# A change to a kernel

A Trainium2 kernel in Tile for eight cores. Each change is traced through the code before it is run; then its result is given, and at the end why.

## The inputs

From the reference program:

~~~python
D_MODEL = 2048
BATCH = 1
SEQ = 256
DEPTH = 2
N_MIXERS = 2
N_ATTN_LAYERS = (DEPTH + 1) // 2
N_CONV_LAYERS = DEPTH // 2
HEAD_DIM = 128
N_HEADS = D_MODEL // HEAD_DIM
N_KV_HEADS = 4
N_REP = N_HEADS // N_KV_HEADS
IDX_HEADS = 16
IDX_DIM = 64
TOPK_MAX = 256
Q_BLOCK = 128
CONV_WIDTH = 3
FFN_HIDDEN = int(math.ceil(8 * D_MODEL / 3 / 256) * 256)
ROPE_THETA = 10000.0
RMS_EPS = 1e-6
Q_COLS = N_HEADS * HEAD_DIM
KV_COLS = N_KV_HEADS * HEAD_DIM
QI_COLS = IDX_HEADS * IDX_DIM
ATTN_IN_COLS = Q_COLS + 2 * KV_COLS + QI_COLS + IDX_DIM + IDX_HEADS
ATTN_SPLITS = (Q_COLS, Q_COLS + KV_COLS, Q_COLS + 2 * KV_COLS,
               Q_COLS + 2 * KV_COLS + QI_COLS, Q_COLS + 2 * KV_COLS + QI_COLS + IDX_DIM)
kernel_name = "hybrid_dsa_shortconv_swiglu"
_drawn_inputs = setup_float32
def setup_float32(seed: int = 0) -> dict:
    key = jax.random.key(0)
    ks = jax.random.split(key, 16)
    f32 = jnp.float32
    def w(k, shape, fan_in):
        return jax.random.normal(k, shape, f32) * (fan_in ** -0.5)
    def gain(k, shape):
        return 1.0 + 0.02 * jax.random.normal(k, shape, f32)
    na, nc = N_ATTN_LAYERS, N_CONV_LAYERS
    return {
        "x": jax.random.normal(ks[0], (BATCH, SEQ, D_MODEL), f32),
        "attn_norm": gain(ks[1], (na, D_MODEL)),
        "attn_w_in": w(ks[2], (na, D_MODEL, ATTN_IN_COLS), D_MODEL),
        "attn_q_norm": gain(ks[3], (na, HEAD_DIM)),
        "attn_k_norm": gain(ks[4], (na, HEAD_DIM)),
        "attn_w_out": w(ks[5], (na, N_HEADS * HEAD_DIM, D_MODEL), N_HEADS * HEAD_DIM),
        "conv_norm": gain(ks[6], (nc, D_MODEL)),
        "conv_w_in": w(ks[7], (nc, D_MODEL, 3 * D_MODEL), D_MODEL),
        "conv_w": w(ks[8], (nc, CONV_WIDTH, D_MODEL), CONV_WIDTH),
        "conv_w_out": w(ks[9], (nc, D_MODEL, D_MODEL), D_MODEL),
        "ffn_norm": gain(ks[10], (DEPTH, D_MODEL)),
        "ffn_w_gate": w(ks[11], (DEPTH, D_MODEL, FFN_HIDDEN), D_MODEL),
        "ffn_w_up": w(ks[12], (DEPTH, D_MODEL, FFN_HIDDEN), D_MODEL),
        "ffn_w_down": w(ks[13], (DEPTH, FFN_HIDDEN, D_MODEL), FFN_HIDDEN),
    }
def setup_float32(seed=0):
    import zlib
    import numpy as np
    out = dict(_drawn_inputs(seed))
    spreads = {}
    factors = {'attn_q_norm': 8.0, 'attn_k_norm': 8.0, 'conv_norm': 2.828, 'ffn_norm': 3.277}
    for name, (base, spread) in spreads.items():
        noise = np.random.default_rng([zlib.crc32(name.encode()), seed]).standard_normal(out[name].shape)
        drawn = base * np.exp(spread * noise) if base else spread * noise
        out[name] = jnp.asarray(drawn.astype(out[name].dtype))
    for name, factor in factors.items():
        out[name] = (out[name] * factor).astype(out[name].dtype)
    return out
def setup_inputs():
    return {k: jnp.asarray(v).astype(jnp.bfloat16) for k, v in setup_float32(0).items()}
~~~

## The kernel

This version passes the check below.

~~~python
import numpy as np
import concourse.bass as bass
from concourse import mybir
BF = mybir.dt.bfloat16
F32 = mybir.dt.float32
ACT = mybir.ActivationFunctionType
OP = mybir.AluOpType
AX = mybir.AxisListType
G8 = [list(range(8))]
ALL = ("core_a", "core_b", "hbm")
NEG = -1.0e30
EPS = 1e-6
def input_shard_spec():
    return {
        "attn_w_out": (None, None, ALL),
        "conv_w": (None, None, ALL),
        "conv_norm": (None, ALL),
        "conv_w_out": (None, None, ALL),
        "ffn_norm": (None, ALL),
        "ffn_w_gate": (None, None, ALL),
        "ffn_w_up": (None, None, ALL),
        "ffn_w_down": (None, ALL, None),
    }
def _tables():
    def cs(dim):
        inv = 1.0 / (np.float32(10000.0) ** (np.arange(0, dim, 2, dtype=np.float32) / np.float32(dim)))
        ang = np.arange(256, dtype=np.float32)[:, None] * inv[None, :].astype(np.float32)
        return np.cos(ang).astype(np.float32), np.sin(ang).astype(np.float32)
    ch, sh = cs(128)
    ci, si = cs(64)
    tab = np.concatenate([ch, sh, ci, -si, si], axis=1)
    return np.ascontiguousarray(tab.reshape(2, 128, 224).transpose(1, 0, 2)).astype(np.float32)
def kernel(tc, ins, outs):
    nc = tc.nc
    out = outs[0]
    sync = mybir.DependencyInfo(mybir.DependencyClass.Sync, mybir.DependencyReason.DATA)
    pid = nc.sync.partition_id()
    pidv = nc.vector.partition_id()
    grp = pid // 2
    wdmas = []
    ncoll = [0]
    def coll(outs_, ins_, pattern, kind, inc=16):
        ncoll[0] += 1
        with tc.collective(replica_groups=G8, shared_outs=[outs_], sems=1, stream=f"c{ncoll[0]}") as cc:
            cc.remote_dma_broadcast_einops(outs_, ins_, remote_sem=cc.sems[0], **{kind: pattern})
            cc.wait_inc(cc.sems[0], inc, acquire=[outs_])
    def wload(dst, src, depth=3):
        d = nc.sync.dma_start(out=dst, in_=src)
        if len(wdmas) >= depth:
            tc.add_manual_dep(d.ins, wdmas[-depth].ins.name, sync, reason="throttle")
        wdmas.append(d)
        return d
    with (
        tc.sbuf_pool(name="const", bufs=1) as cp,
        tc.sbuf_pool(name="wts", bufs=1) as wp,
        tc.sbuf_pool(name="act", bufs=1) as ap,
        tc.psum_pool(name="psum", bufs=1) as pp,
        tc.manual_schedule(engines={mybir.EngineType.PE, mybir.EngineType.Activation, mybir.EngineType.DVE}),
    ):
        def ps(tag, bufs, dtype=F32, name=None):
            n = 512 if dtype == F32 else 1024
            return pp.tile([128, n], dtype, tag=tag, bufs=bufs, name=name or tag)
        tab_d = nc.inline_tensor(_tables(), name="ropetab")
        idn_d = nc.inline_tensor(np.eye(128, dtype=np.float32), name="identity")
        fill = cp.tile([128, 512], BF, name="fill")
        nc.vector.memset(fill[:], 0.0)
        gains = cp.tile([28, 128], BF, name="gains")
        nc.scalar.dma_start(out=gains[0:16, :], in_=ins["attn_norm"][0].rearrange("(k p) -> k p", p=128))
        ident_b = cp.tile([128, 128], BF, name="ident_b")
        ident_f = cp.tile([128, 128], F32, name="ident_f")
        nc.scalar.dma_start(out=ident_f[:], in_=idn_d[:])
        ones_f = cp.tile([128, 128], F32, name="ones_f")
        nc.vector.memset(ones_f[:], 1.0)
        pfill = pp.tile([128, 512], F32, name="pfill")
        def keep_warm(n, after=None):
            for _ in range(n):
                i = nc.tensor.matmul(pfill[:], lhsT=fill[:, 0:128], rhs=fill[:], start=True, stop=True)
                if after is not None:
                    tc.add_manual_dep(i.ins, after.ins.name, sync, reason="pace")
        keep_warm(8)
        caus_b = cp.tile([128, 128], BF, name="caus_b")
        nc.gpsimd.memset(caus_b[:], 0.0)
        nc.gpsimd.affine_select(out=caus_b[:], in_=caus_b[:], pattern=[[-1, 128]], compare_op=OP.is_ge,
                                fill=NEG, base=0, channel_multiplier=1)
        nc.vector.tensor_copy(ident_b[:], ident_f[:])
        mhalf = cp.tile([128, 3], F32, name="mhalf")
        nc.vector.memset(mhalf[:], -0.5)
        warm = cp.tile([128, 4], F32, name="warm")
        nc.scalar.activation(warm[:, 0:3], mhalf[:], ACT.Exp)
        wsend = cp.tile([128, 2], BF, name="wsend")
        nc.vector.memset(wsend[:], 0.0)
        wrecv = cp.tile([128, 8, 2], BF, name="wrecv")
        coll(wrecv[:], wsend[:], "R p f -> S p R f", "repeat")
        gT = cp.tile([128, 28], F32, name="gT")
        agf = gT[:, 0:16]
        fg = gT[:, 16:20].rearrange("p (l j) -> p l j", l=2)
        cg = gT[:, 20:22]
        cwf = gT[:, 22:28].rearrange("p (w j) -> p w j", w=3)
        m_t = [cp.tile([128, 6, 128], BF, name=f"m{t}") for t in range(2)]
        for t in range(2):
            nc.gpsimd.memset(m_t[t][0:64, 5], 0.0)
        wo = wp.tile([128, 16, 256], BF, name="wo")
        def gu_tiles(layer, cs=range(8)):
            return [wp.tile([128, 2, 1472], BF, tag="gu", bufs=8, name=f"gu{layer}_{c}") for c in cs]
        def dn_tiles(layer):
            return [wp.tile([128, 2048], BF, tag="dn", bufs=6, name=f"dn{layer}_{c}") for c in range(6)]
        def load_gu(layer, tiles):
            for c in range(8):
                for o, w in ((768, "ffn_w_up"), (0, "ffn_w_gate")):
                    wload(tiles[c][:, :, o:o + 704], ins[w][layer, c * 256:(c + 1) * 256, :].rearrange("(k p) f -> p k f", p=128))
        def load_dn(layer, tiles):
            for c in range(6):
                r0 = c * 128 if c < 5 else 576
                wload(tiles[c][:], ins["ffn_w_down"][layer, r0:r0 + 128, :])
        xres = ap.tile([128, 2, 256], F32, name="xres")
        def newton_rsqrt(v, n, tagp, pool):
            I32 = mybir.dt.int32
            y = pool.tile([128, n], F32, tag=tagp + "y", bufs=2, name="nry")
            a = pool.tile([128, n], F32, tag=tagp + "a", bufs=2, name="nra")
            hv = pool.tile([128, n], F32, tag=tagp + "h", bufs=2, name="nrh")
            nc.vector.tensor_scalar(y[:].bitcast(I32), v.bitcast(I32), 1, None, OP.logical_shift_right)
            nc.vector.tensor_scalar(y[:].bitcast(I32), y[:].bitcast(I32), -1.0, float(0x5F3759DF - 0x80000000), OP.mult, OP.add)
            nc.vector.tensor_scalar(hv[:], v, 0.5, None, OP.mult)
            for it in range(3):
                nc.vector.scalar_tensor_tensor(a[:], y[:], y[:, 0:1], hv[:], OP.mult, OP.mult)
                nc.vector.scalar_tensor_tensor(y[:], a[:], 1.5, y[:], OP.subtract, OP.mult)
            return y
        def proj_out(w, src, t):
            p = ps("mm", 2)
            for j in range(2):
                for kt in range(16):
                    nc.tensor.matmul(p[:, j * 128:(j + 1) * 128], lhsT=w[:, kt, j * 128:(j + 1) * 128],
                                     rhs=src[:, kt // 2, (kt % 2) * 128:(kt % 2) * 128 + 128],
                                     start=(kt == 0), stop=(kt == 15))
            xr = xres[:, :, t * 128:(t + 1) * 128]
            nc.vector.tensor_tensor(xr, p[:, 0:256].rearrange("p (j f) -> p j f", j=2), xr, OP.add)
        def xsend(gain, t):
            xr = xres[:, :, t * 128:(t + 1) * 128]
            msg = ap.tile([128, 258], BF, tag="msg", bufs=2, name="msg")
            sq = ap.tile([128, 2, 128], F32, tag="sq", bufs=1, name="sq")
            nc.scalar.activation(sq[:], xr, ACT.Square)
            for j in range(2):
                nc.vector.tensor_scalar(msg[:, j * 128:(j + 1) * 128], xr[:, j], gain[:, j:j + 1], None, OP.mult)
            p = ps("tp", 2)
            for j in range(2):
                nc.tensor.matmul(p[:, 0:1], lhsT=sq[:, j], rhs=ones_f[:, 0:1], start=(j == 0), stop=(j == 1))
            nc.vector.tensor_copy(msg[:, 256:257], p[:, 0:1])
            nc.vector.tensor_tensor(msg[:, 257:258], p[:, 0:1], msg[:, 256:257], OP.subtract)
            ev = ap.tile([128, 8, 258], BF, tag="xg", bufs=2, name="xg")
            coll(ev[:], msg[:], "R p f -> S p R f", "repeat")
            return ev
        def xstat(ev):
            ss = ap.tile([128, 1], F32, tag="ss", bufs=2, name="ss")
            nc.vector.tensor_reduce(ss[:], ev[:, :, 256:258], AX.XY, OP.add)
            nc.vector.tensor_scalar(ss[:], ss[:], 1.0 / 2048, EPS, OP.mult, OP.add)
            ry = newton_rsqrt(ss[:], 1, "nc", ap)
            dg = ap.tile([128, 128], F32, tag="dg", bufs=1, name="dg")
            nc.vector.tensor_scalar(dg[:], ident_f[:], ry[:, 0:1], None, OP.mult)
            return dg
        def xbc(dg):
            pb = ps("tp", 2)
            nc.tensor.matmul(pb[:, 0:128], lhsT=ones_f[:], rhs=dg[:], start=True, stop=True)
            rsb = ap.tile([128, 128], F32, tag="rsb", bufs=2, name="rsb")
            nc.vector.tensor_copy(rsb[:], pb[:, 0:128])
            return rsb
        def mmk(p, w_of, ev):
            for kt in range(16):
                nc.tensor.matmul(p, lhsT=w_of(kt), rhs=ev[:, kt // 2, (kt % 2) * 128:(kt % 2) * 128 + 128],
                                 start=(kt == 0), stop=(kt == 15))
        oT = [None, None]
        e = [None, None]
        with tc.sbuf_pool(name="attn", bufs=1) as tp:
            xt = [tp.tile([128, 2048], BF, name=f"xt{t}") for t in range(2)]
            for h in range(2):
                for t in range(2):
                    nc.sync.dma_start(out=xt[t][:, h * 1024:(h + 1) * 1024],
                                      in_=ins["x"][0, t * 128:(t + 1) * 128, h * 1024:(h + 1) * 1024])
            xhi = tp.tile([128, 16, 256], BF, name="xhi")
            xlo = tp.tile([128, 16, 256], BF, name="xlo")
            widx = tp.tile([128, 16, 208], BF, name="widx")
            wqkv = tp.tile([128, 16, 512], BF, name="wqkv")
            wi_r = ins["attn_w_in"][0].rearrange("(k p) c -> p k c", p=128)
            for h in range(2):
                kk = slice(8 * h, 8 * h + 8)
                wload(widx[:, kk, 0:128], wi_r[:, kk, bass.ds(pid * 128 + 3072, 128)], 4)
                wload(widx[:, kk, 128:208], wi_r[:, kk, 4096:4176], 4)
            tabi = tp.tile([128, 2, 96], F32, name="tabi")
            wload(tabi[:], tab_d[:, :, 128:224], 6)
            tabh = tp.tile([128, 2, 128], F32, name="tabh")
            wload(tabh[:], tab_d[:, :, 0:128], 6)
            qkn = tp.tile([128, 2, 128], BF, name="qkn")
            wload(qkn[:, 0], ins["attn_q_norm"][0:1, :].broadcast_to([128, 128]), 6)
            wload(qkn[:, 1], ins["attn_k_norm"][0:1, :].broadcast_to([128, 128]), 6)
            for h in range(2):
                kk = slice(8 * h, 8 * h + 8)
                wload(wqkv[:, kk, 0:256], wi_r[:, kk, bass.ds(pid * 256, 256)], 5)
                wload(wqkv[:, kk, 256:384], wi_r[:, kk, bass.ds(grp * 128 + 2048, 128)], 5)
                wload(wqkv[:, kk, 384:512], wi_r[:, kk, bass.ds(grp * 128 + 2560, 128)], 5)
            xsh = tp.tile([128, 2, 256], BF, name="xsh")
            wload(xsh[:], ins["x"][0][:, bass.ds(pid * 256, 256)].rearrange("(t p) f -> p t f", p=128))
            wload(gains[16:20, :], ins["ffn_norm"].rearrange("l (j p) -> (l j) p", p=128), 4)
            wload(gains[20:22, :], ins["conv_norm"][0].rearrange("(j p) -> j p", p=128), 4)
            wload(gains[22:28, :], ins["conv_w"][0].rearrange("w (j p) -> (w j) p", p=128), 4)
            for h in range(2):
                wload(wo[:, 8 * h:8 * h + 8],
                      ins["attn_w_out"][0, h * 1024:(h + 1) * 1024].rearrange("(k p) f -> p k f", p=128))
            gu0 = gu_tiles(0)
            dn0 = dn_tiles(0)
            load_gu(0, gu0)
            load_dn(0, dn0)
            causal = tp.tile([128, 2, 256], F32, name="causal")
            nc.gpsimd.memset(causal[:], 0.0)
            for t in range(2):
                nc.gpsimd.affine_select(out=causal[:, t], in_=causal[:, t], pattern=[[-1, 256]], compare_op=OP.is_ge,
                                        fill=NEG, base=t * 128, channel_multiplier=1)
            sel = tp.tile([128, 16], F32, name="sel")
            nc.vector.tensor_reduce(sel[:], ident_f[:].rearrange("q (r p) -> q p r", p=16), AX.X, OP.add)
            pg = ps("acc", 3, BF)
            nc.tensor.transpose(pg[:, 0:16], gains[0:16, :], ident_b[0:16, 0:16])
            nc.vector.tensor_copy(gT[:, 0:16], pg[:, 0:16])
            pidx = [ps("acc", 3, name=f"pidx{t}") for t in range(2)]
            ms = tp.tile([128, 2], F32, name="ms")
            rs = tp.tile([128, 2], F32, name="rs")
            msn = tp.tile([128, 2], F32, name="msn")
            emsn = tp.tile([128, 2], F32, name="emsn")
            rsk = tp.tile([16, 2, 128], F32, name="rsk")
            def stats(t):
                nc.scalar.activation(xt[t][:], xt[t][:], ACT.Square, accum_out=ms[:, t:t + 1])
                nc.vector.tensor_scalar(msn[:, t:t + 1], ms[:, t:t + 1], 1.0 / 2048, EPS, OP.mult, OP.add)
                nc.gpsimd.tensor_tensor(rs[:, t:t + 1], msn[:, t:t + 1], mhalf[:, 0:1], OP.pow)
            def stats_row(t):
                nc.vector.tensor_scalar(emsn[:, t:t + 1], msn[:, t:t + 1], EPS, None, OP.mult)
                dg = ap.tile([128, 128], F32, tag="dg", bufs=1, name="dg")
                nc.vector.tensor_scalar(dg[:], ident_f[:], rs[:, t:t + 1], None, OP.mult)
                pb = ps("tp", 2)
                nc.tensor.matmul(pb[0:16, 0:128], lhsT=ones_f[:, 0:16], rhs=dg[:], start=True, stop=True)
                nc.vector.tensor_copy(rsk[:, t], pb[0:16, 0:128])
            def idx_mm(c):
                for kt in range(2 * c, 2 * c + 2):
                    for t in range(2):
                        for i, xs in enumerate((xhi, xlo)):
                            nc.tensor.matmul(pidx[t][:, 0:208], lhsT=xs[:, kt, t * 128:(t + 1) * 128], rhs=widx[:, kt],
                                             start=(kt == 0 and i == 0), stop=(kt == 15 and i == 1))
            def split_t(c):
                p = ps(("tp", "mm")[c % 2], 2, BF)
                pv = p[:, 0:512].rearrange("p (k t f) -> p k t f", k=2, t=2)
                for k in range(2):
                    kt = c * 2 + k
                    for t in range(2):
                        nc.tensor.transpose(pv[:, k, t], xt[t][:, kt * 128:(kt + 1) * 128], ident_b[:])
                for k in range(2):
                    kt = c * 2 + k
                    nc.scalar.activation(xhi[:, kt], p[:, k * 256:(k + 1) * 256], ACT.Copy, scale=agf[:, kt:kt + 1])
                for k in range(2):
                    kt = c * 2 + k
                    nc.vector.scalar_tensor_tensor(xlo[:, kt], p[:, k * 256:(k + 1) * 256], agf[:, kt:kt + 1], xhi[:, kt],
                                                   OP.mult, OP.subtract)
            for c in range(8):
                split_t(c)
                if c >= 3:
                    idx_mm(c - 3)
            for c in range(5, 8):
                idx_mm(c)
            qiT = tp.tile([128, 256], F32, name="qiT")
            kiT = tp.tile([128, 256], F32, name="kiT")
            wis = tp.tile([128, 2, 16], F32, name="wis")
            pqkv = [ps("acc", 3, name=f"pqkv{t}") for t in range(2)]
            qT = tp.tile([128, 2, 256], F32, name="qT")
            kT = tp.tile([128, 256], F32, name="kT")
            vv = tp.tile([128, 2, 128], BF, name="vv")
            wio, sc, rl, sca = [], [], [], []
            for t in range(2):
                n = 128 * (t + 1)
                wio.append(tp.tile([128, 2], F32, name=f"wio{t}"))
                sc.append(tp.tile([128, n], F32, name=f"sc{t}"))
                rl.append(tp.tile([128, 2, n], F32, name=f"rl{t}"))
                sca.append(tp.tile([128, n], F32, name=f"sca{t}"))
            def qkv_mm(t, k0, k1):
                for kt in range(k0, k1):
                    nc.tensor.matmul(pqkv[t][:], lhsT=xhi[:, kt, t * 128:(t + 1) * 128], rhs=wqkv[:, kt],
                                     start=(kt == 0), stop=False, skip_group_check=True)
                    nc.tensor.matmul(pqkv[t][:, 0:384], lhsT=xlo[:, kt, t * 128:(t + 1) * 128], rhs=wqkv[:, kt, 0:384],
                                     start=False, stop=(kt == 15), skip_group_check=True)
            def idx_rope(t):
                ri = tp.tile([128, 3, 64], F32, tag="ri", bufs=2, name="ri")
                r2 = tp.tile([128, 3, 64], F32, tag="r2", bufs=2, name="r2")
                pv = pidx[t][:, 0:192].rearrange("p (h f) -> p h f", h=3)
                cosb = tabi[:, t, 0:32].unsqueeze(1).broadcast_to([128, 6, 32])
                nc.vector.tensor_tensor(ri[:].rearrange("p h (a f) -> p (h a) f", a=2),
                                        pidx[t][:, 0:192].rearrange("p (h f) -> p h f", f=32), cosb, OP.mult)
                nsin = tabi[:, t, 32:64].unsqueeze(1).broadcast_to([128, 3, 32])
                psin = tabi[:, t, 64:96].unsqueeze(1).broadcast_to([128, 3, 32])
                nc.vector.tensor_tensor(r2[:, :, 0:32], pv[:, :, 32:64], nsin, OP.mult)
                nc.vector.tensor_tensor(r2[:, :, 32:64], pv[:, :, 0:32], psin, OP.mult)
                nc.vector.tensor_copy(wis[:, t], pidx[t][:, 192:208])
                nc.vector.tensor_tensor(ri[:], ri[:], r2[:], OP.add)
                rk = tp.tile([128, 2, 64], F32, tag="rk", bufs=2, name="rk")
                nc.vector.tensor_copy(rk[:], ri[:, 2:3].broadcast_to([128, 2, 64]))
                nc.vector.tensor_copy(wio[t][:], wis[:, t, bass.ds(pidv * 2, 2)])
                pt = ps("mm", 2)
                nc.tensor.transpose(pt[:, 0:128], ri[:, 0:2].rearrange("p h f -> p (h f)"), ident_f[:])
                nc.tensor.transpose(pt[:, 128:256], rk[:].rearrange("p h f -> p (h f)"), ident_f[:])
                nc.scalar.copy(qiT[:, t * 128:(t + 1) * 128], pt[:, 0:128])
                nc.vector.tensor_copy(kiT[:, t * 128:(t + 1) * 128], pt[:, 128:256])
            def idx_scores(t):
                n = 128 * (t + 1)
                for h in range(2):
                    pscr = ps("mm", 2)
                    nc.tensor.matmul(pscr[:, 0:n], lhsT=qiT[64 * h:64 * h + 64, t * 128:(t + 1) * 128],
                                     rhs=kiT[64 * h:64 * h + 64, 0:n], start=True, stop=True)
                    nc.scalar.activation(rl[t][:, h], pscr[:, 0:n], ACT.Relu)
                nc.vector.scalar_tensor_tensor(sc[t][:], rl[t][:, 0], wio[t][:, 0:1], causal[:, t, 0:n], OP.mult, OP.add)
                nc.vector.scalar_tensor_tensor(sc[t][:], rl[t][:, 1], wio[t][:, 1:2], sc[t][:], OP.mult, OP.add)
                coll(sca[t][:], sc[t][:], "R (S p) f -> S (R p) f", "rearrange")
            def topk(t):
                n = 128 * (t + 1)
                prs = ps("mm", 2)
                nc.tensor.matmul(prs[0:16, 0:n], lhsT=sel[:], rhs=sca[t][:], start=True, stop=True)
                red = tp.tile([16, n], F32, name=f"red{t}")
                nc.vector.tensor_tensor(red[:], prs[0:16, 0:n], rsk[:, 0:t + 1].rearrange("p a f -> p (a f)"), OP.mult)
                for r in range(8):
                    src = red[:]
                    m8 = tp.tile([16, 8], F32, tag="m8", bufs=2, name="m8")
                    nc.vector.max(m8[:], src)
                    mr = nc.vector.match_replace(red[:], m8[:], src, -3.0e38)
                    if t == 1:
                        keep_warm(2, mr)
                    yield
                mloc = tp.tile([16, n], BF, name=f"mloc{t}")
                nc.vector.tensor_scalar(mloc[:], red[:], -2.0e38, NEG, OP.is_gt, OP.mult)
                mall = tp.tile([128, n], BF, name=f"mall{t}")
                coll(mall[:], mloc[:], "R p f -> S (R p) f", "repeat")
                masks[t] = mall
                yield
            masks = [None, None]
            plvs = [None, None]
            def rope(t):
                n = 128 * (t + 1)
                pq = pqkv[t]
                qss = tp.tile([128, 3], F32, tag="qss", bufs=2, name="qss")
                jq = tp.tile([128, 3, 128], F32, tag="jq", bufs=1, name="jq")
                for h in range(3):
                    nc.scalar.activation(jq[:, h], pq[:, h * 128:(h + 1) * 128], ACT.Square, accum_out=qss[:, h:h + 1])
                rstd = tp.tile([128, 3], F32, tag="rstd", bufs=2, name="rstd")
                nc.vector.tensor_scalar(qss[:], qss[:], 1.0 / 128, emsn[:, t:t + 1], OP.mult, OP.add)
                nc.gpsimd.tensor_tensor(rstd[:], qss[:], mhalf[:], OP.pow)
                rq = tp.tile([128, 3, 2, 64], F32, tag="rq", bufs=2, name="rq")
                r2 = tp.tile([128, 3, 2, 64], F32, tag="rq2", bufs=2, name="rq2")
                pv = pq[:, 0:384].rearrange("p (h a f) -> p h a f", h=3, a=2)
                nc.vector.tensor_tensor(rq[:], pv, gt[:, t, :, 0:2], OP.mult)
                yield
                nc.vector.tensor_tensor(r2[:, :, 0], pv[:, :, 1], gt[:, t, :, 2], OP.mult)
                nc.vector.tensor_tensor(r2[:, :, 1], pv[:, :, 0], gt[:, t, :, 3], OP.mult)
                yield
                nc.vector.tensor_tensor(rq[:], rq[:], r2[:], OP.add)
                rqs = tp.tile([128, 3, 128], F32, tag="rqs", bufs=2, name="rqs")
                for h in range(3):
                    nc.scalar.activation(rqs[:, h], rq[:, h].rearrange("p a f -> p (a f)"), ACT.Copy, scale=rstd[:, h:h + 1])
                nc.scalar.activation(vv[:, t], pq[:, 384:512], ACT.Copy, scale=rs[:, t:t + 1])
                yield
                pt = ps("mm", 2)
                for h in range(3):
                    nc.tensor.transpose(pt[:, h * 128:(h + 1) * 128], rqs[:, h], ident_f[:])
                nc.scalar.copy(kT[:, t * 128:(t + 1) * 128], pt[:, 256:384])
                nc.scalar.copy(qT[:, :, t * 128:(t + 1) * 128], pt[:, 0:256].rearrange("p (h f) -> p h f", h=2))
                pl = ps("acc", 3)
                plv = pl[:].rearrange("p (h f) -> p h f", h=2)
                for h in range(2):
                    nc.tensor.matmul(plv[:, h, 0:n], lhsT=qT[:, h, t * 128:(t + 1) * 128], rhs=kT[:, 0:n],
                                     start=(h == 0), stop=False, skip_group_check=True)
                    nc.tensor.matmul(plv[:, h, t * 128:n], lhsT=ident_b[:], rhs=caus_b[:], start=False, stop=False,
                                     skip_group_check=True)
                plvs[t] = plv
                yield
            def softmax(t):
                n = 128 * (t + 1)
                plv = plvs[t]
                for h in range(2):
                    nc.tensor.matmul(plv[:, h, 0:n], lhsT=ident_b[:], rhs=masks[t][:], start=False, stop=(h == 1),
                                     skip_group_check=True)
                nmx = tp.tile([128, 6], F32, tag="nmx", bufs=2, name="nmx")
                nc.vector.tensor_reduce(nmx[:, 0:2], plv[:, :, 0:n], AX.X, OP.max, negate=True)
                pe = tp.tile([128, 2, 256], BF, tag="pe", bufs=2, name="pe")
                for h in range(2):
                    nc.scalar.activation(pe[:, h, 0:n], plv[:, h, 0:n], ACT.Exp, bias=nmx[:, h:h + 1],
                                         accum_out=nmx[:, 2 + h:3 + h])
                yield
                nc.vector.reciprocal(nmx[:, 4:6], nmx[:, 2:4])
                pT = tp.tile([128, t + 1, 2, 128], BF, name=f"pT{t}")
                p = ps("tp", 2, BF)
                pb = tp.tile([128, 2, 256], BF, tag="pb", bufs=2, name="pb")
                for h in range(2):
                    nc.vector.tensor_scalar(pb[:, h, 0:n], pe[:, h, 0:n], nmx[:, 4 + h:5 + h], None, OP.mult)
                    for k in range(t + 1):
                        nc.tensor.transpose(p[:, (2 * k + h) * 128:(2 * k + h + 1) * 128], pb[:, h, k * 128:(k + 1) * 128],
                                            ident_b[:])
                nc.scalar.copy(pT[:].rearrange("p k h f -> p (k h f)"), p[:, 0:2 * n])
                po = ps("mm", 2)
                for k in range(t + 1):
                    nc.tensor.matmul(po[:, 0:256], lhsT=vv[:, k], rhs=pT[:, k].rearrange("p h f -> p (h f)"),
                                     start=(k == 0), stop=(k == t))
                om = ap.tile([128, 256], BF, tag="om", bufs=2, name="om")
                nc.scalar.copy(om[:], po[:, 0:256])
                ev = ap.tile([128, 8, 256], BF, tag="og", bufs=2, name="og")
                coll(ev[:], om[:], "R p f -> S p R f", "repeat")
                oT[t] = ev
                yield
            stats(0)
            idx_rope(0)
            idx_scores(0)
            qkv_mm(0, 0, 2)
            idx_rope(1)
            idx_scores(1)
            stats(1)
            qkx = tp.tile([128, 2, 2, 128], F32, name="qkx")
            for g, sg in ((0, 1.0), (1, -1.0)):
                for a, f in ((0, float(128 ** -0.5)), (1, 1.0)):
                    nc.gpsimd.tensor_scalar(qkx[:, g, a], qkn[:, a], sg * f, None, OP.mult)
            gt = tp.tile([128, 2, 3, 4, 64], F32, name="gt")
            for t in range(2):
                for h, a in ((0, 0), (1, 0), (2, 1)):
                    cos, sin = tabh[:, t, 0:64], tabh[:, t, 64:128]
                    nc.gpsimd.tensor_tensor(gt[:, t, h, 0:2], cos.unsqueeze(1).broadcast_to([128, 2, 64]),
                                            qkx[:, 0, a].rearrange("p (c f) -> p c f", c=2), OP.mult)
                    nc.gpsimd.tensor_tensor(gt[:, t, h, 2], sin, qkx[:, 1, a, 64:128], OP.mult)
                    nc.gpsimd.tensor_tensor(gt[:, t, h, 3], sin, qkx[:, 0, a, 0:64], OP.mult)
            qkv_mm(0, 2, 12)
            stats_row(0)
            stats_row(1)
            qkv_mm(0, 12, 16)
            pg2 = ps("tp", 2, BF)
            nc.tensor.transpose(pg2[:, 0:28], gains[:, :], ident_b[0:28, 0:28])
            nc.scalar.copy(gT[:, 16:28], pg2[:, 16:28])
            for j in range(2):
                p = ps("tp", 2, BF)
                for t in range(2):
                    nc.tensor.transpose(p[:, t * 128:(t + 1) * 128], xsh[:, t, j * 128:(j + 1) * 128], ident_b[:])
                nc.scalar.copy(xres[:, j], p[:, 0:256])
            k0, k1 = topk(0), topk(1)
            r0, r1 = rope(0), rope(1)
            s0, s1 = softmax(0), softmax(1)
            for _ in range(3):
                next(k0)
            next(r0), next(k0), next(r0), next(k0), next(r0), next(k0)
            qkv_mm(1, 0, 8)
            next(r0)
            next(k0), next(k0)
            next(k0)
            next(k1)
            qkv_mm(1, 8, 16)
            next(r1), next(k1), next(r1), next(k1), next(r1), next(k1)
            next(s0)
            next(k1)
            next(s0)
            next(r1)
            next(k1), next(k1), next(k1), next(k1)
            proj_out(wo, oT[0], 0)
            e[0] = xsend(fg[:, 0], 0)
            next(s1), next(s1)
        with tc.sbuf_pool(name="tail", bufs=1, reuse_waits="tile") as qp:
            def hid_mm(gu, ev, i):
                p = ps("acc", 3)
                if i < 5:
                    for j in range(2):
                        mmk(p[:, j * 128:(j + 1) * 128],
                            lambda kt: gu[kt // 2][:, kt % 2, j * 768 + i * 128:j * 768 + (i + 1) * 128], ev)
                else:
                    mmk(p[:, 0:128], lambda kt: gu[kt // 2][:, kt % 2, 640:768], ev)
                return p
            def hid_act(p, rsb, m, i):
                gs = qp.tile([128, 2, 128], F32, tag="gs", bufs=3, name="gs")
                sl = qp.tile([128, 128], F32, tag="sl", bufs=3, name="sl")
                if i < 5:
                    rb = rsb[:].unsqueeze(1).broadcast_to([128, 2, 128])
                    nc.vector.tensor_tensor(gs[:], p[:, 0:256].rearrange("p (j f) -> p j f", j=2), rb, OP.mult)
                    nc.scalar.activation(sl[:], gs[:, 0], ACT.Silu)
                    nc.vector.tensor_tensor(m[:, i], sl[:], gs[:, 1], OP.mult)
                else:
                    nc.vector.tensor_tensor(gs[:, 0], p[:, 0:128], rsb[:], OP.mult)
                    nc.scalar.activation(sl[64:128], gs[0:64, 0], ACT.Silu)
                    nc.vector.tensor_tensor(m[64:128, 5], sl[64:128], gs[64:128, 0], OP.mult)
            def tail_cols(gu):
                for c in range(8):
                    nc.vector.tensor_copy(gu[c][:, :, 704:768], gu[c][:, :, 1408:1472])
            def down_q(dn, m, part, gq, tok):
                p = ps("mm", 2)
                if tok:
                    for k in range(6):
                        nc.tensor.matmul(p[:], lhsT=m[:, k], rhs=dn[k][:, gq * 512:(gq + 1) * 512],
                                         start=(k == 0), stop=(k == 5))
                else:
                    for d in range(4):
                        dt = gq * 4 + d
                        for k in range(6):
                            nc.tensor.matmul(p[:, d * 128:(d + 1) * 128], lhsT=dn[k][:, dt * 128:(dt + 1) * 128],
                                             rhs=m[:, k], start=(k == 0), stop=(k == 5))
                dst = part[:, 2 * gq:2 * gq + 2].rearrange("p a f -> p (a f)")
                if gq % 2:
                    nc.vector.tensor_copy(dst, p[:])
                else:
                    nc.scalar.copy(dst, p[:])
            def a2a(part):
                rc = qp.tile([128, 8, 256], BF, tag="rc", bufs=2, name="rc")
                coll(rc[:], part[:], "R p S f -> S p R f", "rearrange")
                return rc
            def rsum(rc):
                p = ps("mm", 2)
                for r in range(8):
                    nc.tensor.matmul(p[:, 0:256], lhsT=ident_b[:], rhs=rc[:, r], start=(r == 0), stop=(r == 7))
                return p
            def add_res(p, t):
                xr = xres[:, :, t * 128:(t + 1) * 128]
                nc.vector.tensor_tensor(xr, p[:, 0:256].rearrange("p (j f) -> p j f", j=2), xr, OP.add)
            def ffn(gu, dn, ev, t, tok, between):
                m = m_t[t]
                hook = lambda i: between.get(i, lambda: None)()
                dg = xstat(ev)
                if t == 0:
                    tail_cols(gu)
                held = []
                rsb = None
                for i in range(6):
                    held.append((hid_mm(gu, ev, i), i))
                    if i == 1:
                        rsb = xbc(dg)
                    if i >= 1:
                        while held:
                            p, ii = held.pop(0)
                            hid_act(p, rsb, m, ii)
                    hook(i)
                part = qp.tile([128, 8, 256], BF, tag="part", bufs=2, name="part")
                for gq in range(4):
                    down_q(dn, m, part, gq, tok)
                    hook(6 + gq)
                return a2a(part)
            ci = [qp.tile([128, 4, 3, 256], BF, name=f"ci{c}") for c in range(4)]
            ci_r = ins["conv_w_in"][0].rearrange("(k p) c -> p k c", p=128)
            for c in range(4):
                for j in range(3):
                    wload(ci[c][:, :, j], ci_r[:, 4 * c:4 * c + 4, bass.ds(pid * 256 + 2048 * j, 256)])
            co = qp.tile([128, 16, 256], BF, name="co")
            for h in range(2):
                wload(co[:, 8 * h:8 * h + 8],
                      ins["conv_w_out"][0, h * 1024:(h + 1) * 1024].rearrange("(k p) f -> p k f", p=128))
            gu1 = [qp.tile([128, 2, 1472], BF, name=f"gu1_{c}") for c in range(4)] + gu_tiles(1, range(4, 8))
            load_gu(1, gu1)
            dn1 = dn_tiles(1)
            load_dn(1, dn1)
            z = qp.tile([128, 2, 258], F32, name="z")
            nc.gpsimd.memset(z[:, :, 0:2], 0.0)
            def late_attn_out():
                proj_out(wo, oT[1], 1)
                e[1] = xsend(fg[:, 0], 1)
            rc = [None, None]
            rc[0] = ffn(gu0, dn0, e[0], 0, False, {1: late_attn_out})
            def next_x0():
                add_res(rsum(rc[0]), 0)
                e[0] = xsend(cg, 0)
            rc[1] = ffn(gu0, dn0, e[1], 1, False, {2: next_x0})
            bys = [None, None]
            def conv_cu(ev, t, j):
                p = ps("acc", 3)
                for a in range(2):
                    mmk(p[:, a * 128:(a + 1) * 128],
                        lambda kt: ci[kt // 4][:, kt % 4, 1 + a, j * 128:(j + 1) * 128], ev)
                return p
            def conv_z(p, rsb, t, j):
                rb = rsb[:].unsqueeze(1).broadcast_to([128, 2, 128])
                cu = qp.tile([128, 2, 128], F32, tag="gs", bufs=3, name="cu")
                nc.vector.tensor_tensor(cu[:], p[:, 0:256].rearrange("p (j f) -> p j f", j=2), rb, OP.mult)
                nc.vector.tensor_tensor(z[:, j, 2 + t * 128:2 + (t + 1) * 128], cu[:, 0], cu[:, 1], OP.mult)
            def conv_y(y, t, j):
                zz = z[:, j, t * 128:t * 128 + 130]
                nc.vector.tensor_scalar(y[:, j], zz[:, 0:128], cwf[:, 0, j:j + 1], None, OP.mult)
                nc.vector.scalar_tensor_tensor(y[:, j], zz[:, 1:129], cwf[:, 1, j:j + 1], y[:, j], OP.mult, OP.add)
                nc.vector.scalar_tensor_tensor(y[:, j], zz[:, 2:130], cwf[:, 2, j:j + 1], y[:, j], OP.mult, OP.add)
            def conv(ev, t, between):
                hook = lambda i: between.get(i, lambda: None)()
                dg = xstat(ev)
                y = qp.tile([128, 2, 128], F32, tag="y", bufs=2, name="y")
                p0 = conv_cu(ev, t, 0)
                hook(0)
                p1 = conv_cu(ev, t, 1)
                rsb = xbc(dg)
                conv_z(p0, rsb, t, 0)
                conv_z(p1, rsb, t, 1)
                hook(1)
                p = ps("acc", 3)
                for j in range(2):
                    mmk(p[:, j * 128:(j + 1) * 128], lambda kt: ci[kt // 4][:, kt % 4, 0, j * 128:(j + 1) * 128], ev)
                for j in range(2):
                    conv_y(y, t, j)
                rb = rsb[:].unsqueeze(1).broadcast_to([128, 2, 128])
                bb = qp.tile([128, 2, 128], F32, tag="gs", bufs=3, name="bb")
                nc.vector.tensor_tensor(bb[:], p[:, 0:256].rearrange("p (j f) -> p j f", j=2), rb, OP.mult)
                by = ap.tile([128, 256], BF, tag="om", bufs=2, name="by")
                nc.vector.tensor_tensor(by[:].rearrange("p (j f) -> p j f", j=2), bb[:], y[:], OP.mult)
                bg = ap.tile([128, 8, 256], BF, tag="og", bufs=2, name="bg")
                coll(bg[:], by[:], "R p f -> S p R f", "repeat")
                return bg
            xtok = [None, None]
            def conv_out(t):
                proj_out(co, bys[t], t)
                e[t] = xsend(fg[:, 1], t)
                p = ps("tp", 2)
                for j in range(2):
                    nc.tensor.transpose(p[:, j * 128:(j + 1) * 128], xres[:, j, t * 128:(t + 1) * 128], ident_f[:])
                xtok[t] = qp.tile([128, 256], F32, name=f"xk{t}")
                nc.scalar.copy(xtok[t][:], p[:, 0:256])
            def next_x1():
                add_res(rsum(rc[1]), 1)
                e[1] = xsend(cg, 1)
            bys[0] = conv(e[0], 0, {1: next_x1})
            bys[1] = conv(e[1], 1, {1: lambda: conv_out(0)})
            def store(rc_, t):
                p = rsum(rc_)
                fm = ap.tile([128, 256], BF, tag="om", bufs=2, name="fm")
                nc.vector.tensor_tensor(fm[:], p[:, 0:256], xtok[t][:], OP.add)
                fo = ap.tile([128, 8, 256], BF, tag="og", bufs=2, name="fo")
                coll(fo[:], fm[:], "R p f -> S p R f", "repeat")
                nc.scalar.dma_start(out=out[0, t * 128:(t + 1) * 128, :], in_=fo[:].rearrange("p r f -> p (r f)"))
            rc[0] = ffn(gu1, dn1, e[0], 0, True, {1: lambda: conv_out(1)})
            rc[1] = ffn(gu1, dn1, e[1], 1, True, {2: lambda: store(rc[0], 0)})
            store(rc[1], 1)
~~~

## The check

Each version is built for the chip and then run in the instruction-level simulator with its race detector on. The run must end, and the outputs must be finite and agree with the reference within bounds. A version can fail by a data race, a semaphore race, a deadlock, NaN or inf, wrong values, a read of memory that it has not written, or a refusal by the build. The simulator fills memory that was never written with NaN and refuses most reads of bytes that still belong to an earlier tile. Tile gives a tile its slot at its first write; tiles of one tag take their slots in the order in which the code first writes them, while other ready work may be reordered; a deadlock over slots is found when the kernel is built.

## Change 1, to the kernel above

~~~diff
--- before.py
+++ after.py
@@ -106,12 +106,16 @@
             return [wp.tile([128, 2048], BF, tag="dn", bufs=6, name=f"dn{layer}_{c}") for c in range(6)]
         def load_gu(layer, tiles):
             for c in range(8):
-                for o, w in ((768, "ffn_w_up"), (0, "ffn_w_gate")):
-                    wload(tiles[c][:, :, o:o + 704], ins[w][layer, c * 256:(c + 1) * 256, :].rearrange("(k p) f -> p k f", p=128))
+                for k in range(2):
+                    for o, w in ((768, "ffn_w_up"), (0, "ffn_w_gate")):
+                        r0 = c * 256 + k * 128
+                        wload(tiles[c][:, k, o:o + 704], ins[w][layer, r0:r0 + 128, :], 4)
         def load_dn(layer, tiles):
             for c in range(6):
                 r0 = c * 128 if c < 5 else 576
-                wload(tiles[c][:], ins["ffn_w_down"][layer, r0:r0 + 128, :])
+                for h in range(2):
+                    wload(tiles[c][:, h * 1024:(h + 1) * 1024],
+                          ins["ffn_w_down"][layer, r0:r0 + 128, h * 1024:(h + 1) * 1024])
         xres = ap.tile([128, 2, 256], F32, name="xres")
         def newton_rsqrt(v, n, tagp, pool):
             I32 = mybir.dt.int32
@@ -171,16 +175,15 @@
         e = [None, None]
         with tc.sbuf_pool(name="attn", bufs=1) as tp:
             xt = [tp.tile([128, 2048], BF, name=f"xt{t}") for t in range(2)]
-            for h in range(2):
-                for t in range(2):
-                    nc.sync.dma_start(out=xt[t][:, h * 1024:(h + 1) * 1024],
-                                      in_=ins["x"][0, t * 128:(t + 1) * 128, h * 1024:(h + 1) * 1024])
             xhi = tp.tile([128, 16, 256], BF, name="xhi")
             xlo = tp.tile([128, 16, 256], BF, name="xlo")
             widx = tp.tile([128, 16, 208], BF, name="widx")
             wqkv = tp.tile([128, 16, 512], BF, name="wqkv")
             wi_r = ins["attn_w_in"][0].rearrange("(k p) c -> p k c", p=128)
             for h in range(2):
+                for t in range(2):
+                    nc.sync.dma_start(out=xt[t][:, h * 1024:(h + 1) * 1024],
+                                      in_=ins["x"][0, t * 128:(t + 1) * 128, h * 1024:(h + 1) * 1024])
                 kk = slice(8 * h, 8 * h + 8)
                 wload(widx[:, kk, 0:128], wi_r[:, kk, bass.ds(pid * 128 + 3072, 128)], 4)
                 wload(widx[:, kk, 128:208], wi_r[:, kk, 4096:4176], 4)
@@ -195,15 +198,17 @@
                 kk = slice(8 * h, 8 * h + 8)
                 wload(wqkv[:, kk, 0:256], wi_r[:, kk, bass.ds(pid * 256, 256)], 5)
                 wload(wqkv[:, kk, 256:384], wi_r[:, kk, bass.ds(grp * 128 + 2048, 128)], 5)
-                wload(wqkv[:, kk, 384:512], wi_r[:, kk, bass.ds(grp * 128 + 2560, 128)], 5)
+            wload(gains[16:20, :], ins["ffn_norm"].rearrange("l (j p) -> (l j) p", p=128), 5)
+            wload(gains[20:22, :], ins["conv_norm"][0].rearrange("(j p) -> j p", p=128), 5)
+            wload(gains[22:28, :], ins["conv_w"][0].rearrange("w (j p) -> (w j) p", p=128), 5)
+            for h in range(2):
+                kk = slice(8 * h, 8 * h + 8)
+                wload(wqkv[:, kk, 384:512], wi_r[:, kk, bass.ds(grp * 128 + 2560, 128)], 2)
             xsh = tp.tile([128, 2, 256], BF, name="xsh")
-            wload(xsh[:], ins["x"][0][:, bass.ds(pid * 256, 256)].rearrange("(t p) f -> p t f", p=128))
-            wload(gains[16:20, :], ins["ffn_norm"].rearrange("l (j p) -> (l j) p", p=128), 4)
-            wload(gains[20:22, :], ins["conv_norm"][0].rearrange("(j p) -> j p", p=128), 4)
-            wload(gains[22:28, :], ins["conv_w"][0].rearrange("w (j p) -> (w j) p", p=128), 4)
-            for h in range(2):
-                wload(wo[:, 8 * h:8 * h + 8],
-                      ins["attn_w_out"][0, h * 1024:(h + 1) * 1024].rearrange("(k p) f -> p k f", p=128))
+            wload(xsh[:], ins["x"][0][:, bass.ds(pid * 256, 256)].rearrange("(t p) f -> p t f", p=128), 2)
+            for h in range(4):
+                wload(wo[:, 4 * h:4 * h + 4],
+                      ins["attn_w_out"][0, h * 512:(h + 1) * 512].rearrange("(k p) f -> p k f", p=128))
             gu0 = gu_tiles(0)
             dn0 = dn_tiles(0)
             load_gu(0, gu0)
@@ -257,6 +262,8 @@
                                                    OP.mult, OP.subtract)
             for c in range(8):
                 split_t(c)
+                if c == 3:
+                    keep_warm(3)
                 if c >= 3:
                     idx_mm(c - 3)
             for c in range(5, 8):
@@ -275,12 +282,15 @@
                 sc.append(tp.tile([128, n], F32, name=f"sc{t}"))
                 rl.append(tp.tile([128, 2, n], F32, name=f"rl{t}"))
                 sca.append(tp.tile([128, n], F32, name=f"sca{t}"))
-            def qkv_mm(t, k0, k1):
+            def qk_mm(t, k0, k1):
                 for kt in range(k0, k1):
-                    nc.tensor.matmul(pqkv[t][:], lhsT=xhi[:, kt, t * 128:(t + 1) * 128], rhs=wqkv[:, kt],
-                                     start=(kt == 0), stop=False, skip_group_check=True)
-                    nc.tensor.matmul(pqkv[t][:, 0:384], lhsT=xlo[:, kt, t * 128:(t + 1) * 128], rhs=wqkv[:, kt, 0:384],
-                                     start=False, stop=(kt == 15), skip_group_check=True)
+                    for xs in (xhi, xlo):
+                        nc.tensor.matmul(pqkv[t][:, 0:384], lhsT=xs[:, kt, t * 128:(t + 1) * 128], rhs=wqkv[:, kt, 0:384],
+                                         start=(kt == 0 and xs is xhi), stop=(kt == 15 and xs is xlo))
+            def v_mm(t):
+                for kt in range(16):
+                    nc.tensor.matmul(pqkv[t][:, 384:512], lhsT=xhi[:, kt, t * 128:(t + 1) * 128], rhs=wqkv[:, kt, 384:512],
+                                     start=(kt == 0), stop=(kt == 15))
             def idx_rope(t):
                 ri = tp.tile([128, 3, 64], F32, tag="ri", bufs=2, name="ri")
                 r2 = tp.tile([128, 3, 64], F32, tag="r2", bufs=2, name="r2")
@@ -297,34 +307,38 @@
                 rk = tp.tile([128, 2, 64], F32, tag="rk", bufs=2, name="rk")
                 nc.vector.tensor_copy(rk[:], ri[:, 2:3].broadcast_to([128, 2, 64]))
                 nc.vector.tensor_copy(wio[t][:], wis[:, t, bass.ds(pidv * 2, 2)])
+                return ri, rk
+            def idx_tr(t, ri, rk):
                 pt = ps("mm", 2)
                 nc.tensor.transpose(pt[:, 0:128], ri[:, 0:2].rearrange("p h f -> p (h f)"), ident_f[:])
                 nc.tensor.transpose(pt[:, 128:256], rk[:].rearrange("p h f -> p (h f)"), ident_f[:])
                 nc.scalar.copy(qiT[:, t * 128:(t + 1) * 128], pt[:, 0:128])
-                nc.vector.tensor_copy(kiT[:, t * 128:(t + 1) * 128], pt[:, 128:256])
+                nc.scalar.copy(kiT[:, t * 128:(t + 1) * 128], pt[:, 128:256])
             def idx_scores(t):
                 n = 128 * (t + 1)
+                pscr = ps("tp", 2)
+                pv = pscr[:].rearrange("p (h f) -> p h f", h=2)
                 for h in range(2):
-                    pscr = ps("mm", 2)
-                    nc.tensor.matmul(pscr[:, 0:n], lhsT=qiT[64 * h:64 * h + 64, t * 128:(t + 1) * 128],
+                    nc.tensor.matmul(pv[:, h, 0:n], lhsT=qiT[64 * h:64 * h + 64, t * 128:(t + 1) * 128],
                                      rhs=kiT[64 * h:64 * h + 64, 0:n], start=True, stop=True)
-                    nc.scalar.activation(rl[t][:, h], pscr[:, 0:n], ACT.Relu)
+                nc.scalar.activation(rl[t][:], pv[:, :, 0:n], ACT.Relu)
                 nc.vector.scalar_tensor_tensor(sc[t][:], rl[t][:, 0], wio[t][:, 0:1], causal[:, t, 0:n], OP.mult, OP.add)
                 nc.vector.scalar_tensor_tensor(sc[t][:], rl[t][:, 1], wio[t][:, 1:2], sc[t][:], OP.mult, OP.add)
                 coll(sca[t][:], sc[t][:], "R (S p) f -> S (R p) f", "rearrange")
-            def topk(t):
+            reds = [tp.tile([16, 128 * (t + 1)], F32, name=f"red{t}") for t in range(2)]
+            def topk_in(t):
                 n = 128 * (t + 1)
                 prs = ps("mm", 2)
                 nc.tensor.matmul(prs[0:16, 0:n], lhsT=sel[:], rhs=sca[t][:], start=True, stop=True)
-                red = tp.tile([16, n], F32, name=f"red{t}")
-                nc.vector.tensor_tensor(red[:], prs[0:16, 0:n], rsk[:, 0:t + 1].rearrange("p a f -> p (a f)"), OP.mult)
+                nc.vector.tensor_tensor(reds[t][:], prs[0:16, 0:n], rsk[:, 0:t + 1].rearrange("p a f -> p (a f)"), OP.mult)
+            def topk(t):
+                n = 128 * (t + 1)
+                red = reds[t]
                 for r in range(8):
                     src = red[:]
                     m8 = tp.tile([16, 8], F32, tag="m8", bufs=2, name="m8")
                     nc.vector.max(m8[:], src)
                     mr = nc.vector.match_replace(red[:], m8[:], src, -3.0e38)
-                    if t == 1:
-                        keep_warm(2, mr)
                     yield
                 mloc = tp.tile([16, n], BF, name=f"mloc{t}")
                 nc.vector.tensor_scalar(mloc[:], red[:], -2.0e38, NEG, OP.is_gt, OP.mult)
@@ -356,7 +370,6 @@
                 rqs = tp.tile([128, 3, 128], F32, tag="rqs", bufs=2, name="rqs")
                 for h in range(3):
                     nc.scalar.activation(rqs[:, h], rq[:, h].rearrange("p a f -> p (a f)"), ACT.Copy, scale=rstd[:, h:h + 1])
-                nc.scalar.activation(vv[:, t], pq[:, 384:512], ACT.Copy, scale=rs[:, t:t + 1])
                 yield
                 pt = ps("mm", 2)
                 for h in range(3):
@@ -372,6 +385,8 @@
                                      skip_group_check=True)
                 plvs[t] = plv
                 yield
+            def vcopy(t):
+                nc.scalar.activation(vv[:, t], pqkv[t][:, 384:512], ACT.Copy, scale=rs[:, t:t + 1])
             def softmax(t):
                 n = 128 * (t + 1)
                 plv = plvs[t]
@@ -406,10 +421,12 @@
                 oT[t] = ev
                 yield
             stats(0)
-            idx_rope(0)
+            rr0 = idx_rope(0)
+            rr1 = idx_rope(1)
+            idx_tr(0, *rr0)
+            idx_tr(1, *rr1)
             idx_scores(0)
-            qkv_mm(0, 0, 2)
-            idx_rope(1)
+            qk_mm(0, 0, 2)
             idx_scores(1)
             stats(1)
             qkx = tp.tile([128, 2, 2, 128], F32, name="qkx")
@@ -424,10 +441,35 @@
                                             qkx[:, 0, a].rearrange("p (c f) -> p c f", c=2), OP.mult)
                     nc.gpsimd.tensor_tensor(gt[:, t, h, 2], sin, qkx[:, 1, a, 64:128], OP.mult)
                     nc.gpsimd.tensor_tensor(gt[:, t, h, 3], sin, qkx[:, 0, a, 0:64], OP.mult)
-            qkv_mm(0, 2, 12)
             stats_row(0)
+            qk_mm(0, 2, 8)
+            topk_in(0)
+            k0, k1 = topk(0), topk(1)
+            r0, r1 = rope(0), rope(1)
+            s0, s1 = softmax(0), softmax(1)
+            for _ in range(3):
+                next(k0)
+            qk_mm(0, 8, 16)
             stats_row(1)
-            qkv_mm(0, 12, 16)
+            next(r0), next(k0), next(r0), next(k0), next(r0), next(k0)
+            topk_in(1)
+            qk_mm(1, 0, 8)
+            next(k0), next(k0)
+            next(r0)
+            next(k0)
+            next(k1)
+            qk_mm(1, 8, 16)
+            v_mm(0)
+            vcopy(0)
+            next(k1)
+            next(s0)
+            next(k1)
+            next(s0)
+            v_mm(1)
+            vcopy(1)
+            next(r1), next(k1), next(r1), next(k1), next(r1), next(k1)
+            next(r1)
+            next(k1), next(k1), next(k1)
             pg2 = ps("tp", 2, BF)
             nc.tensor.transpose(pg2[:, 0:28], gains[:, :], ident_b[0:28, 0:28])
             nc.scalar.copy(gT[:, 16:28], pg2[:, 16:28])
@@ -436,24 +478,6 @@
                 for t in range(2):
                     nc.tensor.transpose(p[:, t * 128:(t + 1) * 128], xsh[:, t, j * 128:(j + 1) * 128], ident_b[:])
                 nc.scalar.copy(xres[:, j], p[:, 0:256])
-            k0, k1 = topk(0), topk(1)
-            r0, r1 = rope(0), rope(1)
-            s0, s1 = softmax(0), softmax(1)
-            for _ in range(3):
-                next(k0)
-            next(r0), next(k0), next(r0), next(k0), next(r0), next(k0)
-            qkv_mm(1, 0, 8)
-            next(r0)
-            next(k0), next(k0)
-            next(k0)
-            next(k1)
-            qkv_mm(1, 8, 16)
-            next(r1), next(k1), next(r1), next(k1), next(r1), next(k1)
-            next(s0)
-            next(k1)
-            next(s0)
-            next(r1)
-            next(k1), next(k1), next(k1), next(k1)
             proj_out(wo, oT[0], 0)
             e[0] = xsend(fg[:, 0], 0)
             next(s1), next(s1)
~~~

### Trace

1. The diff, in order.
   - `load_gu`/`load_dn`: smaller pieces into the `gu` and `dn` tiles, depth 4 or 3.
   - The `xt` loads are interleaved with the `widx` loads.
   - `wqkv` columns 384:512, `gains` rows 16:28 and `xsh` are reordered; `wo` is loaded in four pieces.
   - `keep_warm(3)` at `c == 3` writes `pfill`.
   - `qkv_mm` becomes `qk_mm` (columns 0:384 of `pqkv[t]`) and `v_mm` (columns 384:512).
   - `idx_rope` is cut into `idx_rope` and `idx_tr`; the `kiT` copy moves from VectorE to ScalarE.
   - `idx_scores`: one `pscr` of tag `tp` for both heads instead of two of tag `mm`; one Relu.
   - `topk` is split into `topk_in` and `topk`; `reds` are named early; paced fillers are removed.
   - `vcopy(t)` leaves `rope`; the main sequence is reordered.

2. Weight loads. Does every byte still get written? For `load_gu`, c=0, k=0 covers rows 0:128, k=1 rows 128:256, and c=7, k=1 rows 1920:2048; each goes to `tiles[c][:, k, o:o + 704]`, the partition that "(k p)" gave. For `load_dn`, c=5 takes rows 576:704 in halves 0:1024 and 1024:2048. `wo`: h=3 covers `kt` 12:16 from rows 1536:2048. The same regions are filled. `wdmas[-depth]` always names an earlier DMA, so no throttle edge points forward.

3. Gains, `xsh`, `xt`. Gains rows 16:28 are first read by the `pg2` transpose, and `gT[:, 16:28]` is copied from it before `xsend(fg[:, 0], 0)`. `xres` is still written from `xsh` before `proj_out(wo, oT[0], 0)` adds to it. `xt` has both halves loaded in the same loop. These are tracked tiles, so readers wait on the writers.

4. `keep_warm(3)` writes `pfill`, which has its own bank and no reader. The fillers dropped from `topk` carried waits only for themselves; `mr` is now unused. Nothing else depended on them.

5. `qk_mm`/`v_mm` share one bank: 512 fp32 make 2048 bytes. Does `start=True` of `v_mm` spoil columns 0:384? By the Trainium skill's PSUM page, `first_mm` clears the has_written bits of the bank and leaves the data. Harm needs an open q/k group. `qk_mm(0, 8, 16)` ends with `stop` at kt=15, `xlo`, long before `v_mm(0)`; `qk_mm(1, 8, 16)` stands before `v_mm(1)`. Within `qk_mm`, kt=0 has start only for `xhi`. TensorE completes matmuls in program order, so both groups are closed when the bits are cleared.

6. Does `v_mm` collide with readers of that bank? `rope(0)` reads `pq` on ScalarE and VectorE in its first three steps, all issued before `v_mm(0)`. `v_mm(1)` comes before `vcopy(1)` and before any `next(r1)`. These are cross-engine accesses to one tensor's bank, which Tile orders.

7. `vv`: `softmax(0)` reads `vv[:, 0]` in its second step. `vcopy(0)` stands before both `next(s0)`. `softmax(1)` reads `vv[:, 0]` and `vv[:, 1]` after both copies. Written before read.

8. Slots of `acc` (3): `pg`, `pidx0`, `pidx1` take slots 0, 1, 2; `pqkv0` follows `pg`, `pqkv1` follows `pidx0`, and the `pl` of `r0` follows `pidx1`, whose last reads are in `idx_rope(1)`. The `pl` of `r1` needs `pqkv0` released, that is after `vcopy(0)`; it is first written in the fourth `next(r1)`, which the code places later. No cycle. Banks: 1 + 2 + 2 + 3 = 8, unchanged.

9. `idx_rope` run twice before `idx_tr`: `ri`, `r2` and `rk` have `bufs=2`, so pairs 0 and 1 live together. `idx_tr` 0 and 1 take the two `mm` slots and are drained by ScalarE; a PSUM read and an fp32 SBUF write are legal there.

10. Generator counts. `topk` yields 8 + 1 = 9 times. k0: 3 + 3 + 2 + 1 = 9, before `next(s0)`. k1: 1 + 1 + 1 + 3 + 3 = 9, before `next(s1)`. r0: 3 + 1 = 4; r1: 3 + 1 = 4. `masks` and `plvs` are set in time. `topk_in(0)` reads `rsk[:, 0:1]` after `stats_row(0)`; `topk_in(1)` reads both rows after `stats_row(1)`. `emsn[:, 0]` and `emsn[:, 1]` also precede `r0` and `r1`.

11. `idx_scores`: `pscr = ps("tp", 2)` is one bank, with `pv[:, h, 0:n]` at columns 0 and 256. For t=0, n=128: h=0 writes columns 0:128, h=1 columns 256:384. For t=1, n=256: 0:256 and 256:512. The ranges are disjoint and fit 2 KiB, and each group is a single matmul, so the second start loses no data. The Relu shapes [128, 2, n] match.

12. But which rows of the PE array are used? `lhsT=qiT[64 * h:64 * h + 64, ...]` and `rhs=kiT[64 * h:64 * h + 64, 0:n]` contract over 64 partitions: h=0 starts at partition 0, h=1 at partition 64. The Trainium skill's TensorE page takes the row tile from the operands' start partition and has matmuls of distinct row groups run concurrently. So the two products sit in row tiles 0 and 64, both with 128 output partitions, in every quadrant of the same bank.

13. Does anything separate them? The PSUM page says different row tiles may not access one bank at the same time, that software must keep them apart, and that two such writes of one tiling mode into one bank × quadrant raise a collision or give wrong sums. Between the h=0 and h=1 matmuls no instruction of another engine intervenes: the Relu now follows both. Both inputs come from `idx_tr` copies that are ready together, so the second has no wait on the first. Tile gives two TensorE instructions queue order only, which does not cover row tiles. Before the change each head called `ps("mm", 2)`, and two live tiles had different banks; that separation is gone. The suspicion holds, for t=0 and again for t=1.

14. Are other matmul neighbours in this state? `stats_row`, `topk_in`, `qk_mm` and `v_mm` contract all 128 partitions. The `gains` transposes start at partition 0. No second case.

15. Weighing: steps 2 to 10 close, and step 12's pair is fixed by program order, not by scheduling luck. The first meeting is `idx_scores(0)`, the two row-tile matmuls into one `tp` bank with nothing between them. The expected failure is a PSUM bank conflict reported as a race, ahead of any effect on the top-k values.

Verdict before the run: it fails with a data race (chance of passing: 5 in 100).

### Result

The version failed with a data race.

~~~text
concourse.bass_interp.WorkerRaceCondition: Worker process crashed during simulation: 1 (exit code 1), 2 (exit code 1), 3 (exit code 1), 4 (exit code 1), 5 (exit code 1), 6 (exit code 1), 7 (exit code 1), 8 (exit code 1)
Worker 1 raised bass_rust.PsumBankConflict: PSUM bank conflict (core 0): PE WRITE(tp_462) and the earlier PE WRITE(tp_462) both use PSUM bank 4, partitions 0-31, and nothing orders them: the earlier instruction is PE instruction #221 and engine PE is only synchronized with PE instructions through #218. PSUM collision: two Tensor Engine matmuls from different row tiles (stationary operands at SBUF partitions 0 and 64, tiling mode 64x128) write the same PSUM bank quadrant (partitions 0-127 and 0-127) without ordering. The PE array runs different row tiles of one tiling mode concurrently; on trn2 [cut]
Prior Instruction I-463 :  PE Matmult wait:S[Activation_88]>=20 out=[dt.float32@tp_462_set:[[512, 128], [1, 128]]] in=[dt.float32@kiT_412_set:[[256, 64], [1, 128]], dt.float32@qiT_411_set:[[256, 64], [1, 128]]] start_tensor_calc=True stop_tensor_calc=True tile_size=(64, 128) tile_position=(0, 0)  layer=timed_kernel
Current Instruction I-464 :  PE Matmult out=[dt.float32@tp_462_set+256:[[512, 128], [1, 128]]] in=[dt.float32@kiT_412_set+16384:[[256, 64], [1, 128]], dt.float32@qiT_411_set+16384:[[256, 64], [1, 128]]] start_tensor_calc=True stop_tensor_calc=True tile_size=(64, 128) tile_position=(64, 0)  update:S[PE_88]+=2 layer=timed_kernel
Prior Instruction Traceback:
File "kernel.py", line 428, in kernel
idx_scores(0)
File "kernel.py", line 322, in idx_scores
nc.tensor.matmul(pv[:, h, 0:n], lhsT=qiT[64 * h:64 * h + 64, t * 128:(t + 1) * 128],
~~~

## Trying a fix

Steps 12 and 13 found this fault. In the message, I-463 and I-464 are the h=0 and h=1 matmuls of idx_scores(0), at tile positions (0, 0) and (64, 0), both writing tp_462 in bank 4. Each head needs its own tile; idx_scores(1) shares the slip and the loop.

~~~diff
--- before.py
+++ after.py
@@ -317,10 +317,9 @@
             def idx_scores(t):
                 n = 128 * (t + 1)
-                pscr = ps("tp", 2)
-                pv = pscr[:].rearrange("p (h f) -> p h f", h=2)
                 for h in range(2):
-                    nc.tensor.matmul(pv[:, h, 0:n], lhsT=qiT[64 * h:64 * h + 64, t * 128:(t + 1) * 128],
+                    pscr = ps("tp", 2)
+                    nc.tensor.matmul(pscr[:, 0:n], lhsT=qiT[64 * h:64 * h + 64, t * 128:(t + 1) * 128],
                                      rhs=kiT[64 * h:64 * h + 64, 0:n], start=True, stop=True)
-                nc.scalar.activation(rl[t][:], pv[:, :, 0:n], ACT.Relu)
+                    nc.scalar.activation(rl[t][:, h], pscr[:, 0:n], ACT.Relu)
                 nc.vector.scalar_tensor_tensor(sc[t][:], rl[t][:, 0], wio[t][:, 0:1], causal[:, t, 0:n], OP.mult, OP.add)
                 nc.vector.scalar_tensor_tensor(sc[t][:], rl[t][:, 1], wio[t][:, 1:2], sc[t][:], OP.mult, OP.add)
~~~

Two live tp tiles have different banks, so row tiles 0 and 64 no longer share one. The tag keeps its two slots and PSUM stays at eight banks. Each Relu drains its own tile, so idx_scores(1) and then stats_row take slots whose last readers stand earlier in the code, without a cycle. The remaining risk is a second fault in the reordered q/k, v or top-k steps that this stop hid; their counts and bank groups close on recount. Chance of passing: 90 in 100.

The patched version passed the check.

The run confirms that a separate `tp` tile and bank per head ends the conflict, and that no second fault shows under this check; the patched version was not run on a chip. It cures the fault: the two row tiles may still overlap, in different banks. It gives up the shared tile and the single Relu over both heads; `mm` stays out of `idx_scores`. The same edit mends `idx_scores(1)`, and no other printed place needs mending.

## Why change 1 failed

The deciding rule stands on the Trainium skill's PSUM page: different row tiles may not access one PSUM bank at the same time, and software must order them. Disjoint columns do not help. Before the change, `pscr = ps("mm", 2)` stood inside the head loop and gave each head its own bank.

A run on a chip could go wrong too: the PSUM page reports error 1004 from such writes at four or more fp32 columns per matmul, and these have 128. The failing version was not run on a chip.

The trace in hindsight. Steps 11 to 13 decided it, at `idx_scores(0)` as step 15 forecast; they hold. Step 13's second case, t=1, was not reached by the failing run. The recounted numbers agree: `k0` and `k1` nine steps each, `r0` and `r1` four each, eight banks, columns 0:128 and 256:384 for t=0. Step 6 miscounts one detail: with `vcopy` taken out of `rope`, `pq` is read in the first two steps of `rope(0)`, not the first three; its conclusion stands. The patched version changes only `idx_scores`, so its passing run settles, under this check, the doubts of steps 2 to 10 on load order, `v_mm` bits, `acc` slots and generator order.

To carry over. When a change merges outputs of matmuls whose operands start at different SBUF partitions, such as 0 and 64, into one PSUM tile, check whether those row tiles write the same bank quadrant without a wait between them; disjoint columns do not separate them.
